# A change to a kernel

A Trainium2 kernel in Tile. Each change is traced through the code before it is run; then its result is given, and at the end why.

## The inputs

From the reference program:

~~~python
D_MODEL = 1024
BATCH = 1
SEQ = 512
DEPTH = 2
PLE_DIM = 256
HEAD_DIM = 64
SB_WIDTH = D_MODEL // 4
SB_HEADS = SB_WIDTH // HEAD_DIM
MLA_WIDTH = D_MODEL // 2
MLA_HEADS = MLA_WIDTH // HEAD_DIM
MLA_NOPE_DIM = 64
MLA_ROPE_DIM = 32
MLA_V_DIM = HEAD_DIM
MLA_Q_RANK = 384
MLA_KV_RANK = 256
CONV_WIDTH = D_MODEL // 4
CONV_K = 3
MIX_WIDTH = SB_WIDTH + MLA_WIDTH + CONV_WIDTH
IN_SIZES = (SB_WIDTH, SB_WIDTH, SB_WIDTH,
            MLA_Q_RANK, MLA_KV_RANK, MLA_ROPE_DIM,
            CONV_WIDTH, CONV_WIDTH, CONV_WIDTH)
IN_WIDTH = sum(IN_SIZES)
D_FF = 2816
Q_BLOCK = 128
ROPE_BASE = 10000.0
EPS = 1e-6
NEG_INF = -1e30
N_HEADS_A = 12
N_KV_A = 4
IDX_HEADS = 8
IDX_DIM = 64
IDX_ROPE_DIM = 32
TOPK_MAX = 256
DIL_PATTERNS = ((128, 1), (512, 4), (2048, 16))
HEADS_PER_DIL = 4
N_MEM_HEADS = 4
MEM_TOKENS = 256
D_FF_2 = ((8 * D_MODEL // 3 + 255) // 256) * 256
BLK = 128
ROPE_THETA = 10000.0
NEG = -1e30
A_IN = sum(A_SIZES)
B_IN = sum(B_SIZES)
def setup_inputs(seed=0):
    out = dict(first_inputs(seed))
    for name, value in second_inputs(seed + 1).items():
        if name != "x":
            out[name + "_2"] = value
    return out
def setup_inputs(seed=0):
    import zlib
    import numpy as np
    out = dict(_drawn_inputs(seed))
    spreads = {}
    factors = {'g_mla_q': 6.565,
     'g_mla_kv': 4.512,
     'g_ple_pre': 3.488,
     'l0_norm_mix_2': 7.922,
     'l0_norm_mem_2': 8.0,
     'l0_norm_ffn_2': 7.766,
     'l1_norm_mix_2': 8.0,
     'l1_norm_mem_2': 22.373,
     'l1_norm_ffn_2': 21.551}
    for name, (base, spread) in spreads.items():
        noise = np.random.default_rng([zlib.crc32(name.encode()), seed]).standard_normal(out[name].shape)
        drawn = base * np.exp(spread * noise) if base else spread * noise
        out[name] = __import__('jax').numpy.asarray(drawn.astype(out[name].dtype))
    for name, factor in factors.items():
        out[name] = (out[name] * factor).astype(out[name].dtype)
    return out
~~~

## The kernel

This version passes the check below. Parts that the changes do not touch are left out, as marked.

~~~python
from contextlib import ExitStack, nullcontext
import concourse.bass as bass
import concourse.tile as tile
from concourse import mybir
import concourse._compat as _compat
def _quiet(msg, *args, **kwargs):
    pass
_compat.warn_once_per_call_stack = _quiet
_compat.log.warn_once_per_call_stack = _quiet
try:
    bass.log.warn_once_per_call_stack = _quiet
except Exception:
    pass
# ... lines 14 to 17 left out
AF = mybir.ActivationFunctionType
ALU = mybir.AluOpType
AX = mybir.AxisListType
PS = bass.MemoryType.PSUM
NEG = -1e30
# ... lines 23 to 30 stand in the diff
SEL_W = 363
STARTED = (12, 13, 2, 0, 6)
HALF_A = (0, 256)
HALF_B = (256, 512)
GAINS1 = ["g_ffn1_pre", "g_ffn1_post", "g_mix_pre", "g_mix_post",
          "g_ffn2_pre", "g_ffn2_post", "g_ple_pre", "g_ple_post"]
GAINS2 = ["l0_norm_mix_2", "l0_norm_mem_2", "l0_norm_ffn_2",
          "l1_norm_mix_2", "l1_norm_mem_2", "l1_norm_ffn_2", "final_norm_2"]
def gain_columns():
# ... lines 40 to 47 left out
        n += 2
        cols["w_conv", i] = n
        n += 6
    for g in GAINS2:
        cols[g, 0] = n
# ... lines 53 to 82 stand in the diff
    def consume(self, m, p, r):
        net = self.net
        c0, c1 = r
        x = net.x[m][:, c0:c1]
        net.V.tensor_tensor(x, p[:, :c1 - c0], x, op=ALU.add)
        net.square_into(self.accs, m, x, r, m >= 6)
        net.S.activation(x, x, AF.Copy, scale=net.g("final_norm_2", 0, m))
    def stats(self, r):
        self.rc[r] = self.net.rstd_cols(self.accs, r, 1024, "at")
    def update(self, r):
        net = self.net
        c0, c1 = r
        net.spread(self.R, r, self.rc[r], "at")
        for k in range(8):
            x = net.x[k][:, c0:c1]
            (net.G if k % 3 == 2 else net.V).tensor_tensor(x, x, self.R[:, c0:c1], op=ALU.mult)
            if k % 2:
                net.nc.sync.dma_start(
                    net.t["out"][(k - 1) * 128:(k + 1) * 128, c0:c1].rearrange("(u p) t -> p u t", p=128),
                    net.x2[k // 2].rearrange("p (u t) -> p u t", u=2)[:, :, c0:c1])
class Net:
    def __init__(self, tc, t):
        self.tc, self.nc, self.t = tc, tc.nc, t
        nc = tc.nc
        self.T, self.S, self.V, self.G = nc.tensor, nc.scalar, nc.vector, nc.gpsimd
        self.n = 0
        self.stage = "s"
        self.tab = None
        self.gcol, _ = gain_columns()
    def nm(self, s):
        self.n += 1
        return f"{self.stage}_{s}_{self.n}"
    def tl(self, role, dt=F32):
        pool, tag, bufs = self.roles[role]
        return pool.tile([128, 512], dt, tag=tag, name=self.nm(tag), bufs=bufs)
    def two(self, role):
# ... lines 119 to 124 stand in the diff
            self.turn += 1
        return self.pp.tile([128, 512], F32, tag=tag, name=self.nm(tag), bufs=BANKS[tag])
    def set_mode(self, attention):
        self.cycle, self.turn = ATT_CYCLE if attention else FFN_CYCLE, 0
    def small(self, w=4):
        return self.pc.tile([128, w], F32, tag=f"sm{w}", bufs=48, name=self.nm("sm"))
    def g(self, name, i, k):
        c = self.gcol[name, i] + k
        return self.gt[:, c:c + 1]
    def split(self, h, l, src, scale=None, eng=None):
        if scale is None:
            self.S.copy(h, src)
            return (eng or self.V).tensor_tensor(l, src, h.bitcast(F32), op=ALU.subtract)
        else:
            self.S.activation(h, src, AF.Copy, scale=scale)
            self.V.scalar_tensor_tensor(l, src, scale, h.bitcast(F32), op0=ALU.mult, op1=ALU.subtract)
    def weights(self, src, nb, width=128):
        per = 512 // width
        res = []
        for b0 in range(0, nb, per):
            m = min(per, nb - b0)
            n = m * width
            raw = self.pw.tile([128, 512], F32, tag="raw", bufs=N_RAW, name=self.nm("raw"))
            self.nc.sync.dma_start(raw[:, :n].rearrange("p (b w) -> p b w", w=width), src[:, b0:b0 + m])
            h = self.pw.tile([128, 512], F32R, tag="wh", bufs=N_W, name=self.nm("wh"))
            l = self.pw.tile([128, 512], F32R, tag="wl", bufs=N_W, name=self.nm("wl"))
            self.S.copy(h[:, :n], raw[:, :n])
            self.w_eng.tensor_tensor(l[:, :n], raw[:, :n], h[:, :n].bitcast(F32), op=ALU.subtract)
            res += [(h[:, b * width:(b + 1) * width], l[:, b * width:(b + 1) * width]) for b in range(m)]
        return res
    def fm(self, name, m):
        a = self.t[name]
        return self.weights(a[m], a.shape[2])
    def mm3(self, out, wh, wl, xh, xl, start, stop):
        T = self.T
        T.matmul(out, wh, xh, start=start, stop=False)
        T.matmul(out, wh, xl, start=False, stop=False)
        T.matmul(out, wl, xh, start=False, stop=stop)
    def gemm_tile(self, out, w, X, r=FULL, off=0):
        n = len(X)
# ... lines 165 to 185 stand in the diff
            self.V.tensor_tensor(out[rows, :], p[rows, :], by[rows, :], op=ALU.mult)
        else:
            self.V.scalar_tensor_tensor(out[rows, :], p[rows, :], factor, by[rows, :], op0=ALU.mult, op1=ALU.mult)
    def gemm_tok(self, out, w, X, ts):
        n = len(X)
        T = self.T
# ... lines 192 to 197 left out
    def square_into(self, accs, j, src, r=FULL, fast=False):
        c0, c1 = r
        n = len(accs)
        acc = accs[j % n][:, c0:c1]
        if j < n:
            self.S.activation(acc, src, AF.Square)
        else:
            sq = self.tl("sq")[:, c0:c1]
            self.S.activation(sq, src, AF.Square)
            (self.V if fast or (n > 1 and j % 2) else self.G).tensor_tensor(acc, acc, sq, op=ALU.add)
    def rstd(self, accs, R, r, dim, tag, post=1.0):
        c0, c1 = r
        nb = (c1 - c0) // 128
        rc = self.rstd_cols(accs, r, dim, tag, post)
        self.spread(R, r, rc, tag)
        return rc
    def rstd_cols(self, accs, r, dim, tag, post=1.0):
        c0, c1 = r
        nb = (c1 - c0) // 128
        acc = accs[0]
        for other in accs[1:]:
            self.V.tensor_tensor(acc[:, c0:c1], acc[:, c0:c1], other[:, c0:c1], op=ALU.add)
        p = self.ps(tag)
        for b in range(nb):
            self.T.matmul(p[:, b:b + 1], acc[:, c0 + b * 128:c0 + (b + 1) * 128], self.ones[:, 0:1],
                          start=True, stop=True)
        return self.rsqrt(p[:, :nb], dim, post)
# ... lines 225 to 255 stand in the diff
        return R, cols
    def setup(self, tmp):
        nc, V, G, pc = self.nc, self.V, self.G, self.pc
        from concourse.masks import make_identity
        self.ident = pc.tile([128, 128], F32, name="ident")
# ... lines 261 to 267 left out
        _, ng = gain_columns()
# ... lines 269 to 275 left out
        G.affine_select(m2, m, pattern=[[-1, 128]], compare_op=ALU.is_ge, fill=-NEG, base=0, channel_multiplier=1)
# ... lines 277 to 279 left out
        G.affine_select(m3, m, pattern=[[-1, 128]], compare_op=ALU.is_gt, fill=NEG, base=0, channel_multiplier=1)
# ... lines 281 to 284 left out
        for a in (64, 96):
            V.tensor_tensor(self.dupr[:, a:a + 32], self.ident[:, 64:96], self.ident[:, 96:128], op=ALU.add)
# ... lines 287 to 289 left out
    def tables(self, role):
        V = self.V
        self.tab = {}
        pos = {}
        for name, src, c in (("latent", "positions", 0), ("index_cos", "positions_2", 5),
                             ("index_sin", "positions_2", 10), ("cos", "positions_2", 15),
                             ("sin", "positions_2", 20)):
            if src not in pos:
                pi = self.tl(role, I32)
                self.nc.scalar.dma_start(pi, self.t[src].to_broadcast([128, 512]))
                pos = {src: self.tl(role)}
                V.tensor_copy(pos[src], pi)
            col = lambda j: self.cst[:, c + j:c + j + 1]
            ang, n = self.tl(role), self.tl(role)
            V.tensor_scalar(ang, pos[src], col(0), None, op0=ALU.mult)
            big = 12582912.0
            V.tensor_scalar(n, ang, 0.15915494309189535, col(1), op0=ALU.mult, op1=ALU.add)
            V.tensor_scalar(n, n, big, big, op0=ALU.add, op1=ALU.subtract)
# ... lines 308 to 310 left out
            for cc in (c1, c2, c3):
                V.scalar_tensor_tensor(ang, n, -cc, ang, op0=ALU.mult, op1=ALU.add)
            V.tensor_scalar(ang, ang, col(2), 3.1415925, op0=ALU.add, op1=ALU.min)
            V.tensor_scalar(ang, ang, -3.1415925, None, op0=ALU.max)
            self.S.activation(ang, ang, AF.Sin)
            V.tensor_scalar(ang, ang, col(3), col(4), op0=ALU.mult, op1=ALU.add)
            self.tab[name] = self.tc.dram_tile([128, 512], F32, name=self.nm("tab"))
            self.nc.scalar.dma_start(self.tab[name], ang)
    def load_table(self, name, role):
        t = self.tl(role)
        self.nc.scalar.dma_start(t, self.tab[name])
        return t
    def ffn_up(self, X, started, wname, R, hid):
        V, S, G = self.V, self.S, self.G
        def finish(f, pg, pu):
            t = self.tl("m")
            V.tensor_tensor(t, pg, R, op=ALU.mult)
            S.activation(t, t, AF.Silu)
            G.tensor_tensor(t, t, R, op=ALU.mult)
            a = self.tl("m")
            V.tensor_tensor(a, pu, t, op=ALU.mult)
            return self.split(hid[f][0], hid[f][1], a)
        def proj(c):
            if c < len(started):
                return started[c]
            w = self.fm(wname, c)
            p = self.ps("mm")
            self.gemm_tile(p, w, X)
            return p
        for f in range(22):
            if f == 4 and self.tab is None:
                with self.tc.issue_after(last.ins):
# ... lines 343 to 383 stand in the diff
            self.V.tensor_tensor(self.x[m][:, c0:c1], p[:, :c1 - c0], self.x[m][:, c0:c1], op=ALU.add)
            self.split_x(X, gname, i, r, m)
        return consume
    def pair(self, role):
        t = self.tl(role, F32R)
        return t[:, 0:256], t[:, 256:512]
    def softmax_pair(self, n, ps, norm):
        V, S = self.V, self.S
        low, den, out = self.small(), self.small(), []
        for s, p in enumerate(ps):
            V.tensor_reduce(low[:, s:s + 1], p[:, :n], axis=AX.X, op=ALU.min)
            P = self.tl("m")
            S.activation(P[:, :n], p[:, :n], AF.Exp, bias=low[:, s:s + 1], scale=-1.0, accum_out=den[:, s:s + 1])
            out.append(P)
        V.reciprocal(den[:, 0:2], den[:, 0:2])
        for s, P in enumerate(out):
            if norm is S:
                S.activation(P[:, :n], P[:, :n], AF.Copy, scale=den[:, s:s + 1])
# ... lines 402 to 404 left out
    def score_pair(self, outs, q, k, qs, ks, rows, mask=None, first=True, last=True):
        T = self.T
        for qi, ki, start, stop in ((0, 0, first, False), (0, 1, False, False), (1, 0, False, last)):
            if qi == 1 and mask is not None:
                for o in outs:
                    T.matmul(o[:, mask[0]], self.identb, mask[1], start=False, stop=False)
            for o, qq, kk, (r0, r1) in zip(outs, q, k, rows):
                T.matmul(o, qq[qi][r0:r1, qs], kk[ki][r0:r1, ks], start=start, stop=stop)
    def pair_out(self, Ps, V, c, Y, hf, causal):
        S, T = self.S, self.T
# ... lines 415 to 417 left out
        for j in range(nj):
            q0 = 128 if causal and j == nj - 1 else 0
            t = self.ps("tr")
# ... lines 421 to 425 left out
            S.copy(halves(h, q0), halves(t, q0))
            self.V.tensor_tensor(halves(l, q0), halves(t, q0), halves(h, q0).bitcast(F32), op=ALU.subtract)
            pts.append((halves(h, q0), halves(l, q0), q0))
        out = self.ps("out")
        for j, (h, l, q0) in enumerate(pts):
            self.mm3(halves(out, q0), V[j][0][:, c:c + 128], V[j][1][:, c:c + 128], h, l, j == 0, j == nj - 1)
        for s in range(2):
            rows = slice(64 * s, 64 * s + 64)
            h, l = (y[rows, hf * 256:hf * 256 + 256] for y in Y)
            src = out[rows, s * 256:s * 256 + 256]
            S.copy(h, src)
            self.V.tensor_tensor(l, src, h.bitcast(F32), op=ALU.subtract)
    def causal_out(self, weights, V, c, Y, halves=(0, 1)):
        for hf in halves:
            self.pair_out([weights(i) for i in (2 * hf, 2 * hf + 1)], V, c, Y, hf, True)
    def causal_pair(self, q, k, rows, V, c, Y, masks=None, halves=(0, 1)):
        def weights(i):
            n = (i + 1) * 128
            outs = [self.ps(("mm", "at")[i % 2]) for _ in range(2)]
            mask = (slice(i * 128, n), self.maskq) if masks is None else (slice(0, n), masks[i])
            self.score_pair([o[:, :n] for o in outs], q, k, slice(i * 128, n), slice(0, n), rows, mask)
            return self.softmax_pair(n, outs, self.norm_eng(i))
        self.causal_out(weights, V, c, Y, halves)
    def norm_eng(self, i):
        return self.G if i < 3 else self.S
    def mem_kv(self, name, gname):
        accs = [self.tl("m"), self.tl("m")]
        X = []
        for k in range(8):
# ... lines 455 to 457 left out
            acc = accs[k % 2][:, 0:256]
            if k < 2:
                self.S.activation(acc, m, AF.Square)
            else:
                self.S.activation(sq, m, AF.Square)
                (self.V if k % 2 else self.G).tensor_tensor(acc, acc, sq, op=ALU.add)
            h, l = self.pair("memx")
            self.split(h, l, m, self.g(gname, 0, k))
            X.append((h, l))
        R = self.tl("m")
        rc = self.rstd(accs, R, (0, 256), 1024, "at")
        K = []
        for m in range(2):
            p = self.ps("mm")
            self.gemm_tile(p[:, :256], self.fm(name + "_k", m), X, (0, 256))
# ... lines 473 to 477 left out
        return K, self.tok_values("mem", name + "_v", X, [rc[:, 0:1], rc[:, 1:2]], 2)
    def mem_pair(self, q, K, V, m, Y):
        for hf in range(2):
            Ps = []
            for i in (2 * hf, 2 * hf + 1):
                outs = [self.ps("at") for _ in range(2)]
# ... lines 484 to 486 left out
            self.pair_out(Ps, V, m * 128, Y, hf, False)
    def tok_values(self, role, name, X, cols, n_tok, first=0, step=1):
        a = self.t[name]
        w = [b for c in range(2) for b in self.weights(a[first + c], 4, 256)]
        res = []
        for tok in range(n_tok):
            ts = slice(tok * 128, (tok + 1) * 128) if step == 1 else slice(tok, 512, step)
            p = self.ps("mm")
            self.gemm_tok(p[:, :256], w, X, ts)
            h, l = self.pair(role if isinstance(role, str) else role[tok])
# ... lines 497 to 499 left out
    def mix1(self, i, X, started):
        V, S, G, T = self.V, self.S, self.G, self.T
        w = f"w_in{i}"
        R, rcol = self.pre_stats("at")
        self.w_eng = G
        while len(started) < M_START:
            p = self.ps("mm")
            self.gemm_tile(p, self.fm(w, len(started)), X)
            started.append(p)
        self.set_mode(True)
        def proj(m):
            if m < len(started):
                return started[m]
            p = self.ps("mm")
            self.gemm_tile(p, self.fm(w, m), X)
            return p
        Y = [None] * 8
        qk = []
        for m in range(4):
# ... lines 519 to 522 left out
            self.split(h, l, t, None, G)
# ... lines 524 to 526 left out
        def latent(m0, n, gname):
            cs, accs = [], [self.tl("m"), self.tl("m")]
# ... lines 529 to 547 left out
        V.tensor_tensor(t, p, R, op=ALU.mult)
        V.tensor_tensor(t, t, tab, op=ALU.mult)
# ... lines 550 to 556 left out
        for m in range(2):
            Y[m] = self.two("y")
            q, k = qk[m], qk[2 + m]
            def weights(i):
                n = (i + 1) * 128
                zs = [self.ps("at") for _ in range(2)]
                self.score_pair([z[:, :n] for z in zs], (q, q), (k, k), slice(i * 128, n), slice(0, n),
                                ((0, 64), (64, 128)), (slice(i * 128, n), self.maskt))
                ws = []
                for z in zs:
                    w, c = self.tl("m"), self.tl("m")
                    S.activation(c[:, :n], z[:, :n], AF.Sigmoid, scale=-1.0)
                    S.activation(w[:, :n], z[:, :n], AF.Sigmoid)
                    rev = c[:, :n][:, ::-1]
                    V.tensor_tensor_scan(rev, rev, self.ones.to_broadcast([128, n]), 1.0, op0=ALU.mult, op1=ALU.mult)
                    V.tensor_tensor(w[:, :n - 1], w[:, :n - 1], c[:, 1:n], op=ALU.mult)
                    ws.append(w)
                return ws
# ... lines 575 to 596 left out
            p = self.ps("mm")
# ... lines 598 to 606 left out
                pk[0] = self.ps("mm")
# ... lines 608 to 615 left out
            pq = self.ps("mm")
# ... lines 617 to 630 left out
    def rope_tile(self, p, RC, RS, role, order=None, scale=None):
# ... lines 632 to 635 left out
        self.G.tensor_tensor(a, s, a, op=ALU.add)
# ... lines 637 to 651 left out
        self.G.tensor_tensor(C, C, R, op=ALU.mult)
        self.G.tensor_tensor(Sn, Sn, R, op=ALU.mult)
# ... lines 654 to 660 left out
    def mix2a(self, X, started):
        V, S, G, T = self.V, self.S, self.G, self.T
        R, rcol = self.pre_stats("at")
        self.w_eng = G
        while len(started) < L_START:
            p = self.ps("mm")
            self.gemm_tile(p, self.fm("l0_w_in", len(started)), X)
# ... lines 668 to 673 left out
            p = self.ps("mm")
            self.gemm_tile(p, self.fm("l0_w_in", m), X)
# ... lines 676 to 680 left out
        self.mul_from(a, p, R, rows=slice(64, 128))
# ... lines 682 to 705 left out
                outs = [self.ps("at") for _ in range(2)]
# ... lines 707 to 734 left out
        Y = [None] * 8
# ... lines 736 to 762 left out
    def mix2b(self, X):
        V, S, G, T = self.V, self.S, self.G, self.T
        R, rcol = self.pre_stats("at")
# ... lines 766 to 768 left out
            started[m] = self.ps("mm")
# ... lines 770 to 790 left out
            p = self.ps("mm")
            self.gemm_tile(p, self.fm("l1_w_in", m), X)
            return p
        Y = [None] * 4
        for m in range(2):
            Y[2 + m] = self.two("y")
            qm = self.mem_queries(proj(12 + m), R)
            self.mem_pair(qm, mem[0], mem[1], m, Y[2 + m])
        RC, RS = self.rope_tables("cos", "sin", R)
        heads = []
        for m in range(2):
            k3, qg = [], []
            for g in range(3):
                order = None if g == 0 else 4
                k3.append(self.rope_tile(proj(4 * g + 2 + m), RC, RS, "k", order))
                qg.append(self.rope_tile(proj(4 * g + m), RC, RS, "q", order, -0.125))
# ... lines 807 to 809 left out
        for m in range(2):
            Y[m] = self.two("q")
            self.dilated_out(heads[m], vs, m, Y[m])
        return Y
    def stat(self, w):
        return self.pa.tile([128, w], F32, tag=f"st{w}", bufs=4, name=self.nm("st"))
    def dilated_weights(self, qg, k3, sel, mask):
        V, S, T = self.V, self.S, self.T
        rows = ((0, 64), (64, 128))
        st = self.stat(64)
        v = st.rearrange("p (l q x c) -> p l q x c", l=2, q=2, x=2)
        P = [[], []]
        for i in range(4):
            n = slice(i * 128, (i + 1) * 128)
            outs = [self.ps("at") for _ in range(2)]
# ... lines 825 to 831 left out
            for s, o in enumerate(outs):
                c = 4 * s + i
                p = self.tl("p")
                if i:
                    V.tensor_reduce(st[:, c:c + 41:40], o.rearrange("p (x k) -> p x k", x=2), axis=AX.X, op=ALU.min)
# ... lines 837 to 839 left out
                for x, (c0, c1) in enumerate(((a0, 256), (256, 512))):
                    S.activation(p[:, c0:c1], o[:, c0:c1], AF.Exp, bias=v[:, x, 0, x, c:c + 1], scale=-1.0,
# ... lines 842 to 844 left out
        q = self.ps("at")
# ... lines 846 to 857 left out
        low, w, f = self.stat(16), self.stat(32), self.stat(32)
        lv = low.rearrange("p (l c) -> p l c", l=2)
        wv, fv = (t.rearrange("p (l x c) -> p l x c", l=2, x=2) for t in (w, f))
        V.tensor_tensor(lv, v[:, :, 0, 0, :], v[:, :, 0, 1, :], op=ALU.min)
        for x in range(2):
            V.tensor_tensor(fv[:, :, x, :], lv, v[:, :, 0, x, :], op=ALU.subtract)
# ... lines 864 to 866 left out
        V.tensor_tensor(lv, wv[:, :, 0, :], wv[:, :, 1, :], op=ALU.add)
        V.reciprocal(low, low)
        for x in range(2):
            V.tensor_tensor(fv[:, x, x, :], fv[:, x, x, :], lv[:, x, :], op=ALU.mult)
        for s in range(2):
            for i, p in enumerate(P[s]):
                c = 4 * s + i
                for x, (c0, c1) in enumerate(((0 if i else 128, 256), (256, 512))):
                    (V, V)[x].tensor_scalar(p[:, c0:c1], p[:, c0:c1], fv[:, x, x, c:c + 1], None, op0=ALU.mult)
        return P
    def dilated_out(self, P, vs, m, Y):
        T, S, V = self.T, self.S, self.V
        c = slice(m * 128, m * 128 + 128)
        pts = []
        for j in range(4):
            for blocks in ([(P[s][j], 128) if b == 0 else (P[s][j + 1], 0) if j < 3 else None
                            for s in range(2) for b in range(2)],
                           [(P[s][j], 256 + 128 * g) for g in range(2) for s in range(2)]):
                t = self.ps("tr")
                for b, blk in enumerate(blocks):
                    if blk is not None:
                        T.transpose(t[:, b * 128:(b + 1) * 128], blk[0][:, blk[1]:blk[1] + 128], self.ident)
                own = lambda x: x if blocks[1] is not None else x.rearrange("p (s q) -> p s q", s=2)[:, :, 0:128]
                h, l = self.two("pt")
                S.copy(own(h), own(t))
                V.tensor_tensor(own(l), own(t), own(h).bitcast(F32), op=ALU.subtract)
                pts.append((h, l))
        by_res = [self.ps("mm") for _ in range(2)]
        out = [self.ps("out"), self.ps("at")]
        heads = lambda x, n: x.rearrange("p (s q) -> p s q", s=2)[:, :, n * 128:n * 128 + 128]
        for j in range(4):
            h, l = pts[2 * j + 1]
            o = by_res[j // 2][:, j % 2 * 256:j % 2 * 256 + 256]
            for g in (1, 2):
                k = slice(g * 256 - 256, g * 256)
                self.mm3(o, vs[g][j][0][:, c], vs[g][j][1][:, c], h[:, k], l[:, k], g == 1, g == 2)
            h, l = pts[2 * j]
            v = vs[0][j][0][:, c], vs[0][j][1][:, c]
            if j == 0:
                self.mm3(out[0], *v, h, l, True, False)
            else:
                self.mm3(heads(out[j // 2], j % 2), *v, heads(h, 0), heads(l, 0), False, j % 2 == 1)
                if j < 3:
                    self.mm3(heads(out[(j + 1) // 2], (j + 1) % 2), *v, heads(h, 1), heads(l, 1), j == 1, False)
        y = self.tl("e")
        for s in range(2):
            r = slice(64 * s, 64 * s + 64)
            for b in range(2):
                S.copy(y[r, :].rearrange("p (j r) -> p r j", r=4)[:, 2 * b:2 * b + 2, :],
                       by_res[b][r, :].rearrange("p (r s j) -> p r s j", r=2, s=2)[:, :, s, :])
        for s in range(2):
            r = slice(64 * s, 64 * s + 64)
            for b in range(2):
                yb = y[r, b * 256:b * 256 + 256]
                V.tensor_tensor(yb, out[b][r, s * 256:s * 256 + 256], yb, op=ALU.add)
        self.split(*Y, y)
    def class_columns(self):
        p = self.ps("at")
        for r in range(4):
            self.T.matmul(p[:, r:r + 1], self.accs[0][:, r:512:4], self.ones[:, 0:1], start=True, stop=True)
        rc = self.rsqrt(p[:, :4], 1024)
        return [rc[:, r:r + 1] for r in range(4)]
    def ffn_phase(self, X, started, wname, i, post, nxt, start):
        self.stage = f"{wname}_{i}"
        self.w_eng = self.V
        if started is None:
            started = self.gemm_start(False, f"{wname}_gu", 0, N_START, X)
        with ExitStack() as st:
            ph = st.enter_context(self.tc.tile_pool(name=self.nm("hid"), bufs=1, reuse_waits="tile"))
            self.roles = dict(self.base_roles, yg=(ph, "yg", 6))
            hid = [(ph.tile([128, 512], F32R, name=self.nm("hh")), ph.tile([128, 512], F32R, name=self.nm("hl")))
                   for _ in range(22)]
# ... lines 939 to 947 stand in the diff
                fin.stats(HALF_B)
                fin.update(HALF_B)
                return None, None
            X2 = self.new_X()
            self.ffn_down(hid, f"{wname}_dn", self.plain_consumer(X2, nxt, 0))
            return X2, None
    def attn_pools(self, st, roles):
        self.pa = st.enter_context(self.tc.tile_pool(name=self.nm("att"), bufs=1, reuse_waits="tile"))
        self.w_eng = self.V
        self.roles = dict(self.base_roles)
        for role, n in roles.items():
            self.roles[role] = self.roles[n] if isinstance(n, str) else (self.pa, role, n)
    def run(self):
        tc, nc = self.tc, self.nc
        S, V, G = self.S, self.V, self.G
        with ExitStack() as top:
            self.pc = top.enter_context(tc.tile_pool(name="const", bufs=1))
            self.pw = top.enter_context(tc.tile_pool(name="w", bufs=1))
            self.px = top.enter_context(tc.tile_pool(name="x", bufs=1))
            self.base_roles = {"X": (self.px, "X", 16), "m": (self.px, "m", 8), "sq": (self.px, "sq", 2)}
            self.roles = self.base_roles
            self.x2 = [self.px.tile([128, 1024], F32, name=f"x{k}") for k in range(4)]
# ... lines 970 to 976 stand in the diff
                    nc.sync.dma_start(self.x[item], self.t["x"][item])
                else:
                    c, half = divmod(item - 8, 2)
                    ws[c] += self.weights(self.t["ffn10_gu"][c][:, 4 * half:4 * half + 4], 4)
            self.pp = top.enter_context(tc.tile_pool(name="psum", bufs=1, space=PS))
            X = self.new_X()
            for k in range(8):
                self.split_x(X, "g_ffn1_pre", 0, FULL, k)
            self.stage = "ffn10_0"
            self.set_mode(False)
            started = []
            for w in ws:
                started.append(self.ps("mm"))
# ... lines 990 to 1010 stand in the diff
                with ExitStack() as st:
                    if l == 0:
                        self.attn_pools(st, dict(e=5, k=4, tb=2, v=4, mem=4, q=12, memx="q", sc=3, y=4, pt=12))
                    else:
                        self.attn_pools(st, dict(p=16, memx="p", k=6, mem="k", q=6, e=5, y=8, pt=8, tb="m"))
                    Y = self.mix2a(X, started) if l == 0 else self.mix2b(X)
                    X2 = self.new_X()
                    order = (6, 7, 0, 1, 2, 3, 4, 5) if l == 0 else (2, 3, 0, 1)
                    self.out_tiles(lambda m: self.fm(f"l{l}_w_out", m), Y, order,
# ... lines 1020 to 1022 left out
    def ple_phase(self, X, started, i, nxt, start):
        nc, V, S, G = self.nc, self.V, self.S, self.G
        self.stage = f"ple{i}"
        self.w_eng = self.V
        with ExitStack() as st:
# ... lines 1028 to 1034 stand in the diff
                t = self.tl("m")
                V.tensor_tensor(t[:, c0:c1], p[:, :c1 - c0], R[:, c0:c1], op=ALU.mult)
                S.activation(t[:, c0:c1], t[:, c0:c1], AF.Sigmoid)
                if len(yg) <= m:
                    yg.append(self.tl("yg"))
                e = pr[m]
                G.tensor_tensor(e[:, c0:c1], t[:, c0:c1], e[:, c0:c1], op=ALU.mult)
                self.square_into(accs, m, e[:, c0:c1], r, m >= 6)
                S.activation(yg[m][:, c0:c1], e[:, c0:c1], AF.Copy, scale=self.g("g_ple_post", i, m))
# ... lines 1044 to 1051 left out
            for c in range(2):
                w = self.weights(self.t[f"ple_proj{i}"][c], 8)
                for m in range(4):
                    p = self.ps("mm")
                    self.gemm_tile(p, w, P, FULL, m * 2)
                    t = pa.tile([128, 512], F32, name=self.nm("pr"))
                    S.copy(t, p)
                    pr.append(t)
# ... lines 1060 to 1080 stand in the diff
def _fm(w):
    import numpy as np
    k, m = w.shape
    if m % 128:
        w = np.concatenate([w, np.zeros((k, 128 - m % 128), w.dtype)], axis=1)
# ... lines 1086 to 1094 left out
def _layout(t):
# ... lines 1096 to 1105 left out
    for i in range(2):
        for n in ("1", "2"):
            d[f"ffn{n}{i}_gu"] = gate_up(t[f"w{n}_gate"][i], t[f"w{n}_up"][i])
            d[f"ffn{n}{i}_dn"] = _fm(t[f"w{n}_down"][i])
        w = t["w_in"][i]
        z64 = np.zeros((1024, 64), w.dtype)
        d[f"w_in{i}"] = _fm(np.concatenate(
# ... lines 1113 to 1122 left out
        d[f"w_out{i}"] = _fm(t["w_out"][i])
        d[f"ple_gate{i}"] = _fm(t["w_ple_gate"][i])
        d[f"ple_proj{i}"] = _group(_fm(t["w_ple_proj"][i]), 4)
    for l in range(2):
        w = t[f"l{l}_w_gate_up_2"]
        d[f"l{l}_gu"] = gate_up(w[:, :2816], w[:, 2816:])
        d[f"l{l}_dn"] = _fm(t[f"l{l}_w_down_2"])
# ... lines 1130 to 1136 left out
    d["l0_w_in"] = _fm(np.concatenate(
# ... lines 1138 to 1162 left out
    def put(c, freq, cos, mult, add=0.0):
# ... lines 1164 to 1167 left out
        cst[:, c + 4] = add
# ... lines 1169 to 1186 left out
    d["mask16"] = np.where(ok, 0.0, -NEG).astype(np.float32)
    return d
def kernel(**inputs):
    import numpy as np
    import concourse.bacc as bacc
# ... lines 1192 to 1198 stand in the diff
    aps["out"] = nc.dram_tensor("out_0_dram", (1024, 512), F32, kind="ExternalOutput").ap()
    with tile.TileContext(nc, schedule_with_timeline_sim=True) as tc:
        Net(tc, aps).run()
    r = run_bass_kernel_spmd(nc, [arrays], core_ids=[0])
    return np.ascontiguousarray(r.results[0]["out_0_dram"].T).reshape(1, 512, 1024)
~~~

## The check

Each version is built for the chip and then run in the instruction-level simulator with its race detector on. The run must end, and the outputs must be finite and agree with the reference within bounds. A version can fail by a data race, a semaphore race, a deadlock, NaN or inf, wrong values, a read of memory that it has not written, or a refusal by the build. The simulator fills memory that was never written with NaN and refuses most reads of bytes that still belong to an earlier tile. Tile gives a tile its slot at its first write; tiles of one tag take their slots in the order in which the code first writes them, while other ready work may be reordered; a deadlock over slots is found when the kernel is built. The race detector takes semaphore waits and drains, with what follows from them, as order. Queue order serves between TensorE's matmuls and transposes, except in the row-tile case below; on another engine it does not order a compute instruction's write after an earlier compute instruction's read, whatever the distance. It also counts as data races, when nothing orders them, two engines on one PSUM bank and 32-partition quadrant, reads included; two matmuls from different row tiles of one tiling mode into one bank and quadrant; and two Pool instructions in which different Q7 cores both read or both write the same 16 partitions, the cores being counted from each operand's start partition. A wait on an engine's compute instruction covers its earlier compute instructions. Most reads of SBUF or PSUM bytes last written under another tensor's name are refused, padding included.

## Change 1, to the kernel above

~~~diff
--- before.py
+++ after.py
@@ -23,8 +23,8 @@
 EPS = 1e-6
 FULL = (0, 512)
 FULL_SLICE = slice(0, 512)
-N_RAW, N_W = 3, 6
-N_START = 3
+N_RAW, N_W = 3, 9
+N_FIRST, N_START = 3, 4
 ORDER = (0, 8, 1, 2, 9, 3, 10, 4, 5, 11, 6, 7, 12, 13)
 M_START, L_START = 6, 5
 B0, B1, BQ, BM, BH = 4, 4, 4, 4, 3
@@ -53,30 +53,52 @@
         n += 8
     return cols, n
 class PostNorm:
-    def __init__(self, net, gname, i, role, factor, nxt, nxt_i):
+    def __init__(self, net, gname, i, role, factor, nxt, nxt_i, start):
         self.net, self.gain, self.role, self.factor, self.nxt = net, (gname, i), role, factor, (nxt, nxt_i)
         self.yg, self.accs, self.rc = [], [net.tl("m")], {}
         self.X = None
+        _, self.name, self.m0, n = self.start = start
+        self.ws = [[] for _ in range(n)]
+        self.todo = [(c, h) for h in range(2) for c in range(n)]
+    def load(self, n=1):
+        net = self.net
+        for _ in range(n):
+            if self.todo:
+                c, h = self.todo.pop(0)
+                self.ws[c] += net.weights(net.t[self.name][self.m0 + c][:, 4 * h:4 * h + 4], 4)
     def consume(self, m, p, r):
         net = self.net
         c0, c1 = r
         if len(self.yg) <= m:
             self.yg.append(net.tl(self.role(m)))
+        net.square_into(self.accs, m, p[:, :c1 - c0], r, m >= 6)
         net.S.activation(self.yg[m][:, c0:c1], p[:, :c1 - c0], AF.Copy, scale=net.g(*self.gain, m))
-        net.square_into(self.accs, m, p[:, :c1 - c0], r, m >= 6)
     def stats(self, r):
         self.rc[r] = self.net.rstd_cols(self.accs, r, 1024, "at", self.factor)
+    def spread(self, r):
+        self.R = self.net.spread_bank(r, self.rc[r], "at")
     def update(self, r):
         net = self.net
+        V = net.V
         c0, c1 = r
         if self.X is None:
-            self.X, self.R = net.new_X(), net.tl("m")
-        net.spread(self.R, r, self.rc[r], "at")
+            self.X = net.new_X()
+        R, low = self.R, None
         for k in range(8):
-            y = self.yg[k][:, c0:c1]
-            net.V.tensor_tensor(y, y, self.R[:, c0:c1], op=ALU.mult)
-            net.G.tensor_tensor(net.x[k][:, c0:c1], net.x[k][:, c0:c1], y, op=ALU.add)
-            net.split_x(self.X, *self.nxt, r, k)
+            y, x = self.yg[k][:, c0:c1], net.x[k][:, c0:c1]
+            V.tensor_tensor(y, y, R, op=ALU.mult)
+            V.tensor_tensor(x, y, x, op=ALU.add)
+            h, l = (t[:, c0:c1] for t in self.X[k])
+            g = net.g(*self.nxt, k)
+            net.S.activation(h, x, AF.Copy, scale=g)
+            if k:
+                self.low(*low)
+            low = (l, x, g, h)
+            if k == 7:
+                self.low(*low)
+            yield k
+    def low(self, l, x, g, h):
+        self.net.V.scalar_tensor_tensor(l, x, g, h.bitcast(F32), op0=ALU.mult, op1=ALU.subtract)
 class FinalNorm:
     def __init__(self, net):
         self.net, self.accs, self.R, self.rc = net, [net.tl("m")], net.tl("m"), {}
@@ -119,6 +141,8 @@
         return self.tl(role, F32R), self.tl(role, F32R)
     def pe_order(self, on=True):
         return self.tc.manual_schedule(engines={mybir.EngineType.PE}) if on else nullcontext()
+    def late_order(self, on=True):
+        return self.tc.manual_schedule(engines={mybir.EngineType.PE, mybir.EngineType.DVE}) if on else nullcontext()
     def ps(self, tag):
         if tag == "mm":
             tag = self.cycle[self.turn % len(self.cycle)]
@@ -165,21 +189,40 @@
         c0, c1 = r
         for k in range(n):
             self.mm3(out, *w[off + k], X[k][0][:, c0:c1], X[k][1][:, c0:c1], k == 0, k == n - 1)
-    def gemm_start(self, attention, name, m0, n, X, post=None, ws=None):
+    def gemm_start(self, attention, name, m0, n, X):
         self.set_mode(attention)
-        ws = ws or [self.fm(name, m0 + c) for c in range(n)]
+        ws = [self.fm(name, m0 + c) for c in range(n)]
         pss = [self.ps("mm") for _ in ws]
         with self.pe_order():
             for r in (HALF_A, HALF_B):
-                c0, c1 = r
                 for k in range(len(X)):
-                    for p, w in zip(pss, ws):
-                        self.mm3(p[:, c0:c1], *w[k], X[k][0][:, c0:c1], X[k][1][:, c0:c1],
-                                 k == 0, k == len(X) - 1)
-                    if post is not None and r == HALF_A and k == 1:
-                        post.stats(HALF_B)
-                    if post is not None and r == HALF_A and k == 4:
-                        post.update(HALF_B)
+                    self.start_step(pss, ws, X, r, k)
+        return pss
+    def start_step(self, pss, ws, X, r, k):
+        c0, c1 = r
+        for p, w in zip(pss, ws):
+            self.mm3(p[:, c0:c1], *w[k], X[k][0][:, c0:c1], X[k][1][:, c0:c1], k == 0, k == len(X) - 1)
+    def late_start(self, post, consume_last):
+        attention, _, _, n = post.start
+        self.set_mode(attention)
+        pss = None
+        for k in post.update(HALF_A):
+            if k in (1, 2):
+                post.load()
+            if k == 3:
+                consume_last()
+                post.load(100)
+            if pss is None:
+                pss = [self.ps("mm") for _ in range(n)]
+            if k:
+                self.start_step(pss, post.ws, post.X, HALF_A, k - 1)
+            if k == 4:
+                post.stats(HALF_B)
+            if k == 6:
+                post.spread(HALF_B)
+        self.start_step(pss, post.ws, post.X, HALF_A, 7)
+        for k in post.update(HALF_B):
+            self.start_step(pss, post.ws, post.X, HALF_B, k)
         return pss
     def mul_from(self, out, p, by, factor=None, rows=slice(0, 128)):
         if factor is None:
@@ -225,31 +268,30 @@
     def rsqrt(self, p, dim, post=1.0):
         n = p.shape[1]
         v, rc = self.small(), self.small()
-        self.V.tensor_scalar(v[:, :n], p, 1.0 / dim, EPS, op0=ALU.mult, op1=ALU.add)
+        f = post ** -2.0
+        self.V.tensor_scalar(v[:, :n], p, f / dim, f * EPS, op0=ALU.mult, op1=ALU.add)
         self.G.tensor_tensor(rc[:, :n], v[:, :n], self.mhalf[:, :n], op=ALU.pow)
-        if post != 1.0:
-            rp = self.small()
-            self.V.tensor_scalar(rp[:, :n], rc[:, :n], post, None, op0=ALU.mult)
-            rc = rp
         return rc
-    def spread(self, R, r, rc, tag):
+    def spread_bank(self, r, rc, tag):
         c0, c1 = r
         q = self.ps(tag)
         for b in range((c1 - c0) // 128):
             self.T.matmul(q[:, b * 128:(b + 1) * 128], rc[:, b:b + 1].to_broadcast([128, 128]),
                           self.ident, start=True, stop=True)
-        self.S.copy(R[:, c0:c1], q[:, :c1 - c0])
+        return q[:, :c1 - c0]
+    def spread(self, R, r, rc, tag):
+        self.S.copy(R[:, r[0]:r[1]], self.spread_bank(r, rc, tag))
     def new_X(self, n=8):
         return [self.two("X") for _ in range(n)]
     def split_x(self, X, gname, i, r, k):
         c0, c1 = r
         self.split(X[k][0][:, c0:c1], X[k][1][:, c0:c1], self.x[k][:, c0:c1], self.g(gname, i, k))
     def pre_stats(self, tag, ranges=(HALF_A, HALF_B)):
-        accs, R = [self.tl("m"), self.tl("m")], self.tl("m")
+        accs, R = [self.tl("m")], self.tl("m")
         cols = []
         for r in ranges:
             for k in range(8):
-                self.square_into(accs, k, self.x[k][:, r[0]:r[1]], r)
+                self.square_into(accs, k, self.x[k][:, r[0]:r[1]], r, True)
             rc = self.rstd(accs, R, r, 1024, tag)
             cols += [rc[:, b:b + 1] for b in range((r[1] - r[0]) // 128)]
         self.accs = accs
@@ -343,41 +385,75 @@
                     self.tables("yg")
             last = finish(f, proj(2 * f), proj(2 * f + 1))
     def ffn_down(self, hid, wname, consume, post=None):
-        for m in range(8):
+        def products(p, w, k, r):
+            c0, c1 = r
+            self.mm3(p[:, :c1 - c0], *w[k], hid[k][0][:, c0:c1], hid[k][1][:, c0:c1], k == 0, k == 21)
+        for m in range(7 if post is not None else 8):
             w = self.fm(wname, m)
-            for r in ((HALF_A, HALF_B) if post is not None and m == 7 else (FULL,)):
+            p = self.ps("mm")
+            for k in range(22):
+                products(p, w, k, FULL)
+            consume(m, p, FULL)
+        if post is None:
+            return None
+        w = self.fm(wname, 7)
+        starts = hasattr(post, "load")
+        if starts:
+            post.load(N_W - 6)
+        p = self.ps("mm")
+        for k in range(22):
+            products(p, w, k, HALF_A)
+        with self.late_order() if starts else self.pe_order():
+            consume(7, p, HALF_A)
+            p = self.ps("mm")
+            for k in range(22):
+                products(p, w, k, HALF_B)
+                if k == 5:
+                    post.stats(HALF_A)
+                if k == 12:
+                    post.spread(HALF_A) if starts else post.update(HALF_A)
+                if starts and k in (6, 10, 14):
+                    post.load()
+            if starts:
+                return self.late_start(post, lambda: consume(7, p, HALF_B))
+            consume(7, p, HALF_B)
+    def out_tiles(self, w_fn, Y, order, consume, post=None):
+        def products(p, w, r):
+            c0, c1 = r
+            for j, k in enumerate(order):
+                self.mm3(p[:, :c1 - c0], *w[k], Y[k][0][:, c0:c1], Y[k][1][:, c0:c1], j == 0, j == len(order) - 1)
+                yield j
+        for m in range(5 if post is not None else 8):
+            w = w_fn(m)
+            p = self.ps("mm")
+            for _ in products(p, w, FULL):
+                pass
+            consume(m, p, FULL)
+        if post is None:
+            return None
+        ws = {}
+        for m in (5, 6, 7):
+            ws[m] = w_fn(m)
+            p = self.ps("mm")
+            for _ in products(p, ws[m], HALF_A):
+                pass
+            if m < 7:
+                consume(m, p, HALF_A)
+        post.load(N_W - 6)
+        with self.late_order():
+            consume(7, p, HALF_A)
+            for m in (5, 6, 7):
                 p = self.ps("mm")
-                c0, c1 = r
-                with self.pe_order(r == HALF_B):
-                    for k in range(22):
-                        self.mm3(p[:, :c1 - c0], *w[k], hid[k][0][:, c0:c1], hid[k][1][:, c0:c1], k == 0, k == 21)
-                        if r == HALF_B and k == 5:
-                            post.stats(HALF_A)
-                        if r == HALF_B and k == 12:
-                            post.update(HALF_A)
-                consume(m, p, r)
-    def out_tiles(self, w_fn, Y, order, consume, post=None):
-        todo = [(m, FULL) for m in range(8)]
-        if post is not None:
-            todo[5:] = [(m, r) for r in (HALF_A, HALF_B) for m in (5, 6, 7)]
-        ws = {}
-        with ExitStack() as st:
-            for m, r in todo:
-                if m not in ws:
-                    ws[m] = w_fn(m)
-                w = ws[m]
-                p = self.ps("mm")
-                c0, c1 = r
-                if (m, r) == (5, HALF_B):
-                    st.enter_context(self.pe_order())
-                for j, k in enumerate(order):
-                    self.mm3(p[:, :c1 - c0], *w[k], Y[k][0][:, c0:c1], Y[k][1][:, c0:c1],
-                             j == 0, j == len(order) - 1)
-                    if (m, r, j) == (5, HALF_B, 5):
+                for j in products(p, ws[m], HALF_B):
+                    if (m, j) == (5, 5):
                         post.stats(HALF_A)
-                    if (m, r, j) == (6, HALF_B, 4):
-                        post.update(HALF_A)
-                consume(m, p, r)
+                    if (m, j) == (6, 4):
+                        post.spread(HALF_A)
+                    if (m, j) in ((6, 1), (7, 0), (7, 3)):
+                        post.load()
+                if m < 7:
+                    consume(m, p, HALF_B)
+            return self.late_start(post, lambda: consume(7, p, HALF_B))
     def plain_consumer(self, X, gname, i):
         def consume(m, p, r):
             c0, c1 = r
@@ -939,9 +1015,9 @@
             R = self.pre_stats("at", (HALF_A, HALF_B) if self.tab else (FULL,))[0]
             self.ffn_up(X, started, f"{wname}_gu", R, hid)
             if post is not None:
-                pn = PostNorm(self, post, i, lambda m: "m" if m < 2 else "yg", 0.5, nxt, i)
-                self.ffn_down(hid, f"{wname}_dn", pn.consume, pn)
-                return pn.X, self.gemm_start(*start, pn.X, pn)
+                pn = PostNorm(self, post, i, lambda m: "m" if m < 2 else "yg", 0.5, nxt, i, start)
+                started = self.ffn_down(hid, f"{wname}_dn", pn.consume, pn)
+                return pn.X, started
             if nxt is None:
                 fin = FinalNorm(self)
                 self.ffn_down(hid, f"{wname}_dn", fin.consume, fin)
@@ -970,7 +1046,7 @@
             self.x = [self.x2[k // 2][:, k % 2 * 512:k % 2 * 512 + 512] for k in range(8)]
             with tc.tile_pool(name="setup", bufs=1, reuse_waits="tile") as tmp:
                 self.setup(tmp)
-            ws = [[] for _ in range(N_START)]
+            ws = [[] for _ in range(N_FIRST)]
             self.w_eng = V
             for item in ORDER:
                 if item < 8:
@@ -990,21 +1066,22 @@
                 self.gemm_tile(started[-1], w, X)
             for i in range(2):
                 X, started = self.ffn_phase(X, started, f"ffn1{i}", i, "g_ffn1_post", "g_mix_pre",
-                                            (False, f"w_in{i}", 0, 3))
+                                            (False, f"w_in{i}", 0, N_START))
                 self.stage = f"mix{i}"
                 with ExitStack() as st:
                     self.attn_pools(st, dict(e=7, y=8, q=12, vs=4, c=12, pt=8))
                     Y = self.mix1(i, X, started)
                     self.w_eng = self.V
-                    pn = PostNorm(self, "g_mix_post", i, lambda m: "q", 1.0, "g_ffn2_pre", i)
-                    self.out_tiles(lambda m: self.fm(f"w_out{i}", m), Y, (6, 7, 0, 1, 2, 3, 4, 5), pn.consume, pn)
-                    X, started = pn.X, self.gemm_start(False, f"ffn2{i}_gu", 0, N_START, pn.X, pn)
+                    pn = PostNorm(self, "g_mix_post", i, lambda m: "q", 1.0, "g_ffn2_pre", i,
+                                  (False, f"ffn2{i}_gu", 0, N_START))
+                    started = self.out_tiles(lambda m: self.fm(f"w_out{i}", m), Y, (6, 7, 0, 1, 2, 3, 4, 5), pn.consume, pn)
+                    X = pn.X
                 X, started = self.ffn_phase(X, started, f"ffn2{i}", i, "g_ffn2_post", "g_ple_pre",
                                             (False, f"ple_gate{i}", 0, N_START))
                 if i == 0:
                     nxt, start = ("g_ffn1_pre", 1), (False, "ffn11_gu", 0, N_START)
                 else:
-                    nxt, start = ("l0_norm_mix_2", 0), (False, "l0_w_in", 0, 3)
+                    nxt, start = ("l0_norm_mix_2", 0), (False, "l0_w_in", 0, N_START)
                 X, started = self.ple_phase(X, started, i, nxt, start)
             for l in range(2):
                 self.stage = f"l{l}mix"
@@ -1028,7 +1105,7 @@
             pa = st.enter_context(self.tc.tile_pool(name=self.nm("ple"), bufs=1, reuse_waits="tile"))
             self.roles = dict(self.base_roles, yg=(pa, "yg", 8))
             R = None
-            pn = PostNorm(self, "g_ple_post", i, None, 1.0, nxt[0], nxt[1])
+            pn = PostNorm(self, "g_ple_post", i, None, 1.0, nxt[0], nxt[1], start)
             yg, accs = pn.yg, pn.accs
             def finish(m, p, r):
                 c0, c1 = r
@@ -1060,21 +1137,33 @@
             R = self.pre_stats("at")[0]
             for m, p in enumerate(started):
                 finish(m, p, FULL)
+            def gate(m, w, r):
+                p = self.ps("mm")
+                self.gemm_tile(p[:, :r[1] - r[0]], w, X, r)
+                return p
+            for m in range(len(started), 5):
+                finish(m, gate(m, self.fm(f"ple_gate{i}", m), FULL), FULL)
             ws = {}
-            with ExitStack() as order:
-                for m, r in [(m, FULL) for m in range(len(started), 5)] + [(m, r) for r in (HALF_A, HALF_B) for m in (5, 6, 7)]:
-                    if m not in ws:
-                        ws[m] = self.fm(f"ple_gate{i}", m)
-                    p = self.ps("mm")
-                    if (m, r) == (5, HALF_B):
-                        order.enter_context(self.pe_order())
-                    if (m, r) == (6, HALF_B):
+            for m in (5, 6, 7):
+                ws[m] = self.fm(f"ple_gate{i}", m)
+                p = gate(m, ws[m], HALF_A)
+                if m < 7:
+                    finish(m, p, HALF_A)
+            pn.load(N_W - 6)
+            with self.late_order():
+                finish(7, p, HALF_A)
+                for m in (5, 6, 7):
+                    p = gate(m, ws[m], HALF_B)
+                    if m == 5:
                         pn.stats(HALF_A)
-                    if (m, r) == (7, HALF_B):
-                        pn.update(HALF_A)
-                    self.gemm_tile(p[:, :r[1] - r[0]], ws[m], X, r)
-                    finish(m, p, r)
-            return pn.X, self.gemm_start(*start, pn.X, pn)
+                    else:
+                        pn.load()
+                    if m == 6:
+                        pn.spread(HALF_A)
+                    if m < 7:
+                        finish(m, p, HALF_B)
+                started = self.late_start(pn, lambda: finish(7, p, HALF_B))
+                return pn.X, started
 BANKS = {"mm": 3, "at": 2, "tr": 2, "out": 1}
 ATT_CYCLE = ("mm",)
 FFN_CYCLE = ("mm", "tr", "mm", "tr", "mm", "out")
@@ -1192,7 +1281,7 @@
     from concourse.bass_utils import run_bass_kernel_spmd
     t = {k: np.asarray(v) for k, v in inputs.items()}
     arrays = {f"in_{k}_dram": np.ascontiguousarray(v) for k, v in _layout(t).items()}
-    nc = bacc.Bacc("TRN2", target_bir_lowering=False, num_devices=1)
+    nc = bacc.Bacc("TRN2", target_bir_lowering=False, num_devices=1, dynamic_dma_scratch_size=1024)
     aps = {}
     for k, a in arrays.items():
         aps[k[3:-5]] = nc.dram_tensor(k, a.shape, mybir.dt.from_np(a.dtype), kind="ExternalInput").ap()
~~~

### Trace

1. The diff by hunk.
 - Constants: `N_W` 6→9 (tags wh, wl), `N_START` 3→4, new `N_FIRST` 3.
 - `PostNorm`: takes `start`, gains `load`, `spread`, `low`; `update` becomes a generator that reads R from a PSUM bank of tag "at".
 - `late_order`: manual schedule of PE and DVE.
 - `gemm_start` is reduced; `start_step` and `late_start` are new.
 - `rsqrt`: the factor is folded in before the pow. `spread` is split into `spread_bank` and a copy.
 - `pre_stats`: one accumulator, adds on V.
 - `ffn_down`, `out_tiles`, `ple_phase`: the tail runs under `late_order`.
 - `run`: four started tiles after each phase. `Bacc` gets `dynamic_dma_scratch_size=1024`.

2. Space. Each wh or wl tile is 512 × 4 = 2048 B per partition, so six more cost 12288 B. The scratch is 16 KiB per partition by the Trainium skill's SBUF page; if the new argument sets it to 1024 B, 15360 B come free. Growth is less than the gain. All printed DMAs run from sync or scalar, which the skill's DMA page makes HWDGE, with no descriptor ring in SBUF. The pool totals have omitted lines, so no full sum can be formed. The net change is −3072 B.

3. `rsqrt`. f = post^-2, v = f·(p/dim + EPS), v^-0.5 = post·(p/dim+EPS)^-0.5. For post 0.5, f = 4 and 4^-0.5 = 0.5. The value is right. For post 1.0, f = 1. `v` and `rc` come from `small`, with 48 slots, and one fewer is used.

4. PSUM slots at the FFN tail. `BANKS` is mm 3, at 2, tr 2, out 1, eight in all. `FFN_CYCLE` is mm, tr, mm, tr, mm, out. In `ffn_down` the tiles m=0..6, 7A and 7B follow the cycle. `late_start` calls `set_mode(False)`, turn 0, then takes four tiles: mm, tr, mm, tr. Does any need a slot held by a tile whose consumer is later in DVE or PE order? The calls to `ps` come at k=0, but slots are given at first write, in `start_step` at k=1. The live tile at that point is p(7,B).

5. When is p(7,B) consumed? At k=3, `consume_last` runs, after `start_step` for k=1 (step 0) and k=2 (step 1). The generator yields k, then the body acts. So at k=1 four tiles are written while p(7,B) is held. `ffn_up` uses 44 proj tiles less the started ones. Down uses 9 tiles in a row, and the turn at its start sets which tag p(7,B) has.

6. Count of turns for `ffn10`: `set_mode(False)`, 3 started, then 41 in up, making 44. Down takes turns 44 to 52, so p(7,B) is turn 52, 52 mod 6 = 4, tag mm. The four new tiles need mm 2 and tr 2. With mm at 3 slots, p(7,B) takes one and two are left. The other holders are 7A (turn 51, mod 3, tr) and m=6 (turn 50, mod 2, mm), consumed earlier. It fits.

7. Other FFN phases begun by `late_start`: it sets turn 0 and takes 4, then up takes 40, giving 44 again. `ffn11` after ple is the same. p(7,B) is mm again.

8. `out_tiles` in attention mode: `ATT_CYCLE` is mm only, so p(7,B) is mm. `late_start` then sets FFN mode and takes mm, tr, mm, tr; mm holds three. It fits. The "tr" and "out" banks of attention are released by earlier copies.

9. PLE: four started (turn 4), with ple_proj taking four more through `ps("mm")` in two c rounds: for c in 2, m in 4 gives 8 tiles. Are these after `set_mode`? The proj loop is printed at `w = self.weights(...)` and comes before `finish`. Started tiles hold mm, tr, mm, tr (turns 0 to 3). Proj turns 4 to 11 are mm, out, mm, tr, mm, tr, mm, out. Turn 7 is tr, while both tr slots are held by started tiles 1 and 3. Started tiles are released only by `finish(m, p, FULL)`, which is traced after proj.

10. Does that deadlock? Proj tile 7 (tr) needs a slot freed by started tile 1, whose reader is `finish(1)`: V `tensor_tensor` of p and R. R comes from `pre_stats("at")`, which does not need proj. In `finish`, `e = pr[m]` is read by G, with pr[1] from proj turn 5, done before. Squares and yg follow. So finish(1) needs V, S and G work that is ready and is not held by PE order, since no manual schedule is active there. Is there an in-order bar on first writes across tags? PE matmuls from `pre_stats` (tag "at") are free of tr. Proj turn 6 is mm, with slots: started 0 and 2 hold two, turn 4 holds the third until its S copy. Turn 7 waits for finish(1).

11. Does finish(1) use tags whose earlier writes wait on proj turn 7? Its tiles are "m" (8 slots) and "yg" (8), "sq". Proj writes `pa.tile` pr, with its own name each time, and weights wh/wl. The accumulator and R of `pre_stats` are "m". Nothing printed in proj takes "m"; the "sq" tile for k≥1 is in `pre_stats`, not in proj. For P (the ple input split, lines 1044 to 1051 omitted) the work precedes proj. Weight tags in `finish`: none. finish(0) reads pr[0], written at turn 4.

12. Before the change three started tiles held mm, tr, mm, and proj turns 3 to 10 were tr, mm, out, mm, tr, mm, tr, mm. Turn 7 (tr) and turn 3 shared one free tr slot, which a proj copy releases. The new case relies on the scheduler's reordering instead, and dataflow admits it. Was proj turn 4 at risk? No: mm has a third slot. The circle would need pre_stats to wait on proj, and `stats` reads x only, complete after update HALF_B.

13. The started tiles' scale of release in the FFN: up pairs (0,1), (2,3) come from started; proj(4) is turn 4. R comes from `pre_stats` with "at" banks. No circle. In mix1, `while len(started) < M_START` takes turns 4 and 5 (mm, out), six banks: mm 3, tr 2, out 1. Before, turns 3, 4, 5 did the same. In mix2a L_START 5 gives turn 4, mm. Same final state.

14. "at" banks in `late_start`, two slots. FFN: stats(A) bank, read by V in rsqrt; spread(A) bank, held until update(A) k=7. At k=4 stats(B) takes the second "at" slot (the freed stats(A) one). At k=6 spread(B) needs a slot: stats(B) is freed by its rsqrt `tensor_scalar` at k=4. spread(B) is read only in update(B). Fits. `self.R` is rebound at k=6, but `update` holds local `R, low = self.R, None`, so A's trips 7 stay on A.

15. Data order of stats(B): needs p(7,B) square, in `consume_last` at k=3, before k=4. `square_into(…, m>=6)` puts the m=7 add on V, traced at k=3. In manual DVE order the add waits on S's square; S has no manual order. The m<6 adds run on G before. G's pow for rsqrt is free. `update` writes y over `yg[7][B]`, produced by S at k=3. Fine.

16. Order on PE: start_step(k-1) at trip k needs X[k-1] low, issued on DVE by `self.low(*low)` in trip k, before the yield. At k=7 both low(6) and low(7) come before the yield. Then step 6, then step 7 after the loop. For HALF_B, `start_step(…, k)` at trip k reads X[k], whose low is issued only in trip k+1, except k=7. Does PE read X[k][1] before it is written?

17. Traced order for B: trip 0 writes h(0), `low` is not issued; yield 0; `start_step(HALF_B, 0)` has a matmul on `X[0][1][:, 256:512]`. No write of that half is traced yet: update(A) wrote columns 0:256 only. The dependency tracker orders this read before the later write, so nothing fills the bytes first. X was taken by `new_X` in this phase, in slots that held the earlier X.

18. Does a line close it? In the generator, `if k: self.low(*low)` runs for the previous k, and `yield k` comes after `low = (l, x, g, h)`. At trip 0 `if k` is false. `late_start` has `for k in post.update(HALF_B): self.start_step(…, HALF_B, k)` with no shift, while HALF_A uses `k - 1`. Nothing closes it. Trips 1 to 6 read unwritten `X[k][1]` alike; trip 7 is written.

19. Effect: `X` has 16 slots of 2 tiles × 8, reused from the previous X. The `xl` matmul reads columns 256:512 of a newly placed tile never written there. In the first phase the bytes still belong to the earlier X tile (slot reuse), whose low part was written in full. That is a read refused as another tile's data. It is met in `ffn10`'s tail.

20. Weights: `post.load(N_W - 6)` takes 3, then loads at three places, two more at k 1 and 2, of 8 items with 4 started tiles; 3+3+2 = 8. wh has 9 slots: six for the last down tile (22 blocks of 4 give 6) plus 3. Later loads wait on down matmuls k=3, 7, 11 of HALF_B, all earlier in PE order than the load points' users. The loads' subtractions sit on DVE in manual order at k 6, 10, 14, after those. No circle.

21. DVE operand rules: `tensor_tensor(y, y, R)` has one PSUM input; `low` has SBUF only. `square_into` and the copy on S both read p. Legal.

22. Weighing: the missing low write in update(HALF_B) is certain on every schedule, since tracing order fixes the read before the write. The run is expected to stop at the first such matmul with a read of bytes never written under that X tile. A slot deadlock in the PLE start is only a possibility and was not established.

Verdict before the run: it reads memory that it has not written, or goes out of bounds (chance of passing: 4 in 100).

### Result

The version read memory that it had not written, or went out of bounds.

~~~text
RuntimeError: Attempt to read data for sbuf tensor ffn10_0_X_638_3100 (id: 597) accessed memory that's potentially conflicting with
  - s_X_22_158 (line 139, 
~~~

## Trying a fix

Steps 16 to 19 found this. Counting `nm` calls, `ffn10_0_X_638` is `X[0][1]`, the low tile that `start_step` reads at trip 0 of HALF_B; `s_X_22` is an earlier X tile, likely `X[1][1]`. The message is cut after "line 139".

~~~diff
--- before.py
+++ after.py
@@ -223,5 +223,7 @@
         self.start_step(pss, post.ws, post.X, HALF_A, 7)
         for k in post.update(HALF_B):
-            self.start_step(pss, post.ws, post.X, HALF_B, k)
+            if k:
+                self.start_step(pss, post.ws, post.X, HALF_B, k - 1)
+        self.start_step(pss, post.ws, post.X, HALF_B, 7)
         return pss
     def mul_from(self, out, p, by, factor=None, rows=slice(0, 128)):
~~~

At trip k the generator has issued `low` for k - 1, and by trip 7 for both 6 and 7, so every HALF_B step follows both writes it reads. No tile or slot is added, and the accumulation still runs 0 to 7. The message came from the run, so the build had accepted the slots; the shift only delays PE steps. A race or wrong values hidden behind the first stop remain the main risk. Chance of passing: 85 in 100.

The patched version passed the check.

The run confirms the shift: the check passes, though the patched version was not run on a chip. It cures the fault, and gives up only the step traced ahead of its low part, which was the fault. Four started tiles and the split DVE order stay. No second place needs mending. Where the cause says "Counting `nm` calls", the count guesses that left-out lines, 308 to 310 among them, make none.

## Why change 1 failed

The deciding rule, a refusal of bytes last written under another tile's name, comes from the check and the message. Before the change, `update` called `split_x`, which issued both parts of a tile together, and `gemm_start` traced all of `post.update(HALF_B)` before its first HALF_B matmul. A chip would be harmed too: the products would use what an earlier X tile left in that slot, a wrong correction term of a size that is not shown.

The trace in hindsight. The verdict was right, by the true cause. Step 16 raised the question and steps 17 and 18 decided it; step 19 named the earlier X tile as owner of the bytes, as the message does.

These counts hold: turn 52 mod 6 is 4, tag mm; proj turns 4 to 11; eight loads as 3+3+2 in the FFN tail.

The patched version keeps the four started tiles, the eight proj tiles, the 9 weight slots and the scratch argument, so the doubts of steps 2, 9 and 10 about space and a slot deadlock are settled in the change's favour. Step 2 rested on the argument's assumed meaning and on unprinted pool totals, and step 11 on omitted lines. Step 3 says that one fewer `small` tile is used; the diff removes `rp`, which was made only where `post` is not 1.0, so with a factor of 1.0 the count is unchanged.

To carry over. When a generator defers part of its writes to a later trip, check for each loop that drives it that whatever reads them lags at least as far, and that the last item is consumed after the final flush.
